# A change to a kernel

A Trainium2 kernel in raw Bass. Each change is traced through the code before it is run; then its result is given, and at the end why.

## The inputs

From the reference program:

~~~python
D_MODEL = 1024
BATCH = 1
SEQ = 256
DEPTH = 1
HEAD_DIM = 64
N_BRANCH = 4
BRANCH_WIDTH = D_MODEL // 2
SWA_HEADS = BRANCH_WIDTH // HEAD_DIM
SWA_KV_HEADS = SWA_HEADS // 4
SWA_WINDOW = 128
SWA_BLOCK = 128
CONV_CH = BRANCH_WIDTH
CONV_WIDTH = 31
FOX_HEADS = BRANCH_WIDTH // HEAD_DIM
FOX_QBLOCK = 128
FOX_FGATE_BIAS = 3.0
MOBA_HEADS = BRANCH_WIDTH // HEAD_DIM
MOBA_BLOCK = 256
MOBA_TOPK = 3
MOBA_QCHUNK = 128
D_FF = 2816
FFN_CONV_WIDTH = 3
REL_BUCKETS = 32
REL_MAX_DIST = 128
N_BIAS_HEADS = SWA_HEADS + MOBA_HEADS
EPS = 1e-6
NEG = -1e30
IN_SIZES = (
    SWA_HEADS * HEAD_DIM, SWA_KV_HEADS * HEAD_DIM, SWA_KV_HEADS * HEAD_DIM,
    2 * CONV_CH,
    FOX_HEADS * HEAD_DIM, FOX_HEADS * HEAD_DIM, FOX_HEADS * HEAD_DIM, FOX_HEADS,
    MOBA_HEADS * HEAD_DIM, MOBA_HEADS * HEAD_DIM, MOBA_HEADS * HEAD_DIM,
    N_BRANCH * D_MODEL,
)
D_IN = sum(IN_SIZES)
IN_SPLITS = tuple(int(s) for s in np.cumsum(IN_SIZES)[:-1])
CHUNK = 64
Q_BLOCK = 128
X_HEADS = 4
def setup_inputs(seed=0):
    out = dict(first_inputs(seed))
    for name, value in second_inputs(seed + 1).items():
        if name != "x":
            out[name + "_2"] = value
    return out
def setup_inputs(seed=0):
    import zlib
    import numpy as np
    out = dict(_drawn_inputs(seed))
    spreads = {}
    factors = {'sinks': 3.907,
     'lambda_k2_2': 3.256,
     'xattn_norm_g_2': 5.12,
     'mem_norm_g_2': 5.295,
     'b_gu_2': 47.185,
     'b_down_2': 54.216,
     'final_norm_g_2': 7.928,
     'ffn_norm_g_2': 6.332,
     'b_router_2': 8.0}
    for name, (base, spread) in spreads.items():
        noise = np.random.default_rng([zlib.crc32(name.encode()), seed]).standard_normal(out[name].shape)
        drawn = base * np.exp(spread * noise) if base else spread * noise
        out[name] = __import__('jax').numpy.asarray(drawn.astype(out[name].dtype))
    for name, factor in factors.items():
        out[name] = (out[name] * factor).astype(out[name].dtype)
    return out
~~~

## The kernel

This version passes the check below. Parts that the changes do not touch are left out, as marked.

~~~python
import math
from contextlib import ExitStack
import concourse.bass as bass
import numpy as np
from concourse import mybir
F32 = mybir.dt.float32
F32R = mybir.dt.float32r
I32 = mybir.dt.int32
ALU = mybir.AluOpType
ACT = mybir.ActivationFunctionType
AX = mybir.AxisListType
P = 128
S = 256
# ... lines 14 to 17 left out
BT = BR // P
HD = 64
SWA_H, KV_H = 8, 2
# ... lines 21 to 26 left out
BIAS_H = SWA_H + MOBA_H
# ... lines 28 to 37 left out
CAP = 64
BATCH = 4
OVER = S * TOPK // (CAP + 1)
TOEP = 384
# ... lines 42 to 46 left out
SLOT = 2048
RING = 4
HIGHS = 3
AREAS = 29480
SMALL = 1848
def shape_constants():
    i = np.arange(P)
    parts = {}
    parts["ident"] = np.eye(P)
    parts["flip"] = np.eye(P)[::-1]
    parts["tri"] = (i[:, None] < i[None, :])
    parts["ones"] = np.ones((P, P))
    rot = np.zeros((P, P))
    half = ROT // 2
    for head in range(P // HD):
# ... lines 62 to 64 left out
    parts["rot"] = rot
    freq = np.zeros((P, 1))
    base = (np.float32(THETA) ** (-np.arange(0, ROT, 2, dtype=np.float32) / np.float32(ROT))).astype(np.float32)
# ... lines 68 to 77 stand in the diff
    parts["chunk1"] = np.where(k // CHUNK <= q // CHUNK, 0.0, NEG)
    inv = np.zeros((P, 4 * 16))
# ... lines 80 to 85 stand in the diff
    exact = BUCKETS // 2
    nf = np.maximum(n, 1).astype(np.float32)
    large = exact + (np.log(nf / np.float32(exact)) / np.float32(math.log(MAX_DIST / exact))
                     * np.float32(BUCKETS - exact)).astype(np.int32)
    bucket = np.where(n < exact, n, np.minimum(large, BUCKETS - 1))
    for name, ok in (("diag_swa", (dist >= 0) & (dist < SWA_WINDOW)), ("diag_moba", dist >= 0)):
        e = np.zeros((P, TOEP))
        e[bucket[ok], m[ok]] = 1.0
        e[BUCKETS, ~ok] = NEG
        parts[name] = e
    where, at = {}, 0
    for name, a in parts.items():
# ... lines 98 to 100 left out
    return np.concatenate([np.asarray(a, np.float32) for a in parts.values()], axis=1), where
# ... lines 102 to 112 left out
class Done:
    def __init__(self, handle, by=1):
        self.handle, self.by, self.count, self.at = handle, by, 0, {}
    def step(self, *name):
        self.count += self.by
        if name:
            self.at[name] = self.count
        return self.handle, self.by
    def mark(self, *name):
        self.at[name] = self.count
    def last(self):
# ... lines 124 to 127 left out
    def __init__(self, engine, passed=None):
        self.engine, self.passed = engine, dict(passed or {})
    def wait_ge(self, done, value):
        if self.passed.get(done, 0) < value:
            self.passed[done] = value
            self.engine.wait_ge(done.handle, value)
class Banks:
# ... lines 135 to 141 left out
        for done, step in self.until[b]:
            q.wait_ge(*done[step])
        self.of[name] = b
    def give(self, name, *until):
        b = self.of[name]
        self.until[b] = until
        self.idle.append(b)
class Split:
    def __init__(self, hi, lo):
        self.hi, self.lo = hi, lo
    def __getitem__(self, where):
        return Split(self.hi[where], self.lo[where])
def tiles(ap, n):
    return ap.rearrange("p (n s) -> p n s", n=n)
def hybrid_moe_program(nc, a, out, const_cols):
    ctx = ExitStack()
    with ctx:
        def sem(name):
            return ctx.enter_context(nc.semaphore(name))
        pe, act, dve, pool = (Done(sem(n)) for n in ("pe_done", "act_done", "dve_done", "pool_done"))
        over_pe, over_act, over_dve = (Done(sem(n)) for n in ("over_pe_done", "over_act_done", "over_dve_done"))
        def load_sem(name):
            return Done(sem(name + "_landed"), 16)
        first_in, x_in, rest_in, rows_in, relb_in, bfg_in, sinks_in, wfc_in, lams_in, wrt_in, brt_in, pos_in = (
            load_sem(n) for n in ("first", "x", "rest", "rows", "relb", "bfg", "sinks", "wfc", "lams", "wrt", "brt", "pos"))
# ... lines 167 to 173 stand in the diff
        def rounded(name, col, n):
            return at(name + "_r", col, n, dt=F32R)
        n_const = const_cols["kept"][1]
        CONST, COLS = 0, -(-n_const // 8) * 8
# ... lines 178 to 185 left out
        AR = HIGH0 + HIGHS * SLOT
        AREAS = 53184 - AR
        const_sb = at("const_sb", CONST, n_const)
        cols_sb = at("cols_sb", COLS, 4 * P)
        x = tiles(at("x_sb", X, KT * S), KT)
        h_flat = at("h_sb", H, KT * S)
        h = tiles(h_flat, KT)
        hs = Split(tiles(rounded("h_hi", HH, KT * S), KT), tiles(rounded("h_lo", H, KT * S), KT))
# ... lines 194 to 200 stand in the diff
        sm_at = [SML]
        def small(name, n, parts=P, dt=F32):
            col = sm_at[0]
            sm_at[0] += -(-n // 8) * 8
            assert sm_at[0] <= POSI
            return at(name, col, n, parts, dt)
        def C(name, p0=0, p1=P):
# ... lines 208 to 213 stand in the diff
             ("ffn_b", a["ffn_conv_b"][0], 44), ("final_g", a["final_g"], 8)],
            [("tap0", a["ffn_conv_w"][0, 0], 44), ("tap1", a["ffn_conv_w"][0, 1], 44),
             ("attn_g", a["attn_norm_g_2"][0], 8), ("xattn_g", a["xattn_norm_g_2"][0], 8),
# ... lines 217 to 222 left out
        for t, group in enumerate(rows):
# ... lines 224 to 231 left out
        relb = small("relb", BIAS_H, BUCKETS + 1)
        bfg = small("bfg", 1, FOX_H)
        sinks, neg_sinks = small("sinks", SWA_H), small("neg_sinks", SWA_H)
        wfc = small("wfc", KT * FOX_H).rearrange("p (k n) -> p k n", k=KT)
        wfc_s = Split(small("wfc_hi", KT * FOX_H, dt=F32R).rearrange("p (k n) -> p k n", k=KT),
                      small("wfc_lo", KT * FOX_H, dt=F32R).rearrange("p (k n) -> p k n", k=KT))
# ... lines 238 to 243 stand in the diff
        zz, ez = fz[:, 0:S], fz[:, S:2 * S]
        stats = [small(f"stat{i}", 6) for i in range(8)]
        lamv, lprod = small("lamv", 4), small("lprod", HD)
        xin = at("xin", AR, 2 * D).rearrange("p (t d) -> p t d", t=TT)
        rows_sb = at("rows_sb", AR + 2048, 4 * P)
        YT = AR + 2560
        yt = tiles(at("yt", YT, 16 * S), 16)
        GATE = YT + 16 * S
        gate = tiles(at("gate", GATE, 32 * S), 32)
        diag_const = at("diag_const", GATE, 2 * TOEP)
        QKV = GATE + 32 * S
        free = [QKV]
        def area(name, n, parts=P):
# ... lines 257 to 260 left out
        def split_area(name, n, view):
# ... lines 262 to 264 left out
            assert free[0] <= AR + AREAS
            return view(full), Split(view(rounded(name + "_hi", c + n, n)), view(rounded(name + "_lo", c, n)))
        qa, qc, kc, qd, kd = (tiles(area(n, BT * S), BT) for n in ("qa", "qc", "kc", "qd", "kd"))
# ... lines 268 to 270 left out
        KINDS = ("swa", "moba", "fox")
        SCORE = free[0]
        score = {k: area(f"score_{k}", 384) for k in KINDS}
# ... lines 274 to 285 stand in the diff
            return t[p0:p0 + 2, (head % 2) * S:(head % 2 + 1) * S]
        free[0] = QKV
        MERGED = free[0]
        merged = tiles(area("merged", KT * S), KT)
        merged_s = Split(tiles(rounded("merged_hi", HH, KT * S), KT), tiles(rounded("merged_lo", MERGED, KT * S), KT))
        yt_s = Split(tiles(rounded("yt_hi", free[0], 16 * S), 16), tiles(rounded("yt_lo", YT, 16 * S), 16))
        prod = [at(f"prod{i}", AR + i * 512, 512) for i in range(4)]
        MEM = AR + AREAS - 3 * SLOT
        MEMX, MEMT, MEMN = MEM, MEM + SLOT, MEM + 2 * SLOT
        memx = at("memx", MEMX, SLOT).rearrange("p (t d) -> p t d", t=TT)
        memt, memn = tiles(at("memt", MEMT, SLOT), KT), tiles(at("memn", MEMN, SLOT), KT)
        ms = Split(tiles(rounded("memn_hi", MEMX, SLOT), KT), tiles(rounded("memn_lo", MEMN, SLOT), KT))
# ... lines 298 to 392 left out
        for n in MIX_ORDER:
            for half in range(2):
                w_br, cs = a["w_br"][0, n], slice(half * 512, (half + 1) * 512)
# ... lines 396 to 477 left out
        def tensor_program(e):
            q = Waits(e)
            def matmul(o, lhs, rhs, start, stop):
                return e.matmul(o, lhs, rhs, start=start, stop=stop, skip_group_check=True)
# ... lines 482 to 485 left out
            def turn(name, src, ready, by):
                for i in range(4):
# ... lines 488 to 490 left out
                    for j in range(2):
                        for t in range(TT):
                            last = e.transpose(b[:, j * S + t * P:j * S + (t + 1) * P],
                                               src[:, t, (2 * i + j) * P:(2 * i + j + 1) * P], ident)
                    last.then_inc(*pe.step(name, i))
# ... lines 496 to 506 left out
            def project(name, src, ready, until, n=2):
# ... lines 508 to 510 left out
                for half in range(2):
                    q.wait_ge(*dve["lo", name, half])
# ... lines 513 to 519 left out
            def project_tokens(name, src, ready, until, n=256):
# ... lines 521 to 523 left out
                for t in range(TT):
                    for k in range(KT):
                        q.wait_ge(*dve["lo", name, 2 * k // KT])
# ... lines 527 to 543 left out
            for t, r in enumerate(n_rows):
                q.wait_ge(*rows_ins[t]["rows"])
                m = e.transpose(b[:, t * P:t * P + r], rows_sb[0:r, t * P:(t + 1) * P], ident[0:r, 0:r])
            m.then_inc(*pe.step("cols"))
            banks.give("cols", (dve, "cols"))
            banks.take(q, "diag0")
            banks.take(q, "diag1")
            q.wait_ge(*relb_in["relb"])
            q.wait_ge(*rest_in["rest"])
# ... lines 553 to 560 stand in the diff
                name = ("ka", 0)
                banks.take(q, name)
                b = bank(name)
                w = Split(*(tiles(t, KT) for t in (parts_of(name).hi, parts_of(name).lo)))
                for k in range(KT):
                    q.wait_ge(*dve["lo", name, 2 * k // KT])
# ... lines 567 to 589 left out
            def scores(kind, n):
                pair, r = n // 2, slice(n % 2 * HD, (n % 2 + 1) * HD)
                name = ("scores", kind, n)
                banks.take(q, name)
                b = bank(name)
                if kind == "swa":
# ... lines 596 to 607 stand in the diff
                    q.wait_ge(*dve["kc", 1])
                    q.wait_ge(*fox_in["fox"])
                for c, qs, ks, cs in ((PARTS[0], slice(128, 256), slice(0, 256), slice(0, 256)),
                                      (PARTS[1], slice(0, 128), slice(0, 128), slice(128, 256))):
# ... lines 612 to 620 stand in the diff
                banks.take(q, name)
                b = bank(name)
                q.wait_ge(*ready)
                e.transpose(b[:, 0:128], src[:, 256:384], ident)
                e.transpose(b[:, 128:256], src[:, 0:128], ident)
                e.transpose(b[:, 256:384], src[:, 128:256], ident).then_inc(*pe.step(*name))
                banks.give(name, (act, name))
            def values(kind, n):
# ... lines 629 to 636 left out
                else:
                    vt = vd if kind == "moba" else vc
                    v = [vt[:, kb, n * HD:(n + 1) * HD] for kb in range(2)]
                    q.wait_ge(*act["vd" if kind == "moba" else "vc", 1])
# ... lines 641 to 675 left out
            for n in MIX_ORDER:
                for half in range(2):
                    name = ("br", n, half)
                    w = Split(*(tiles(t, BT) for t in (parts_of(name).hi, parts_of(name).lo)))
                    for jj in range(2):
# ... lines 681 to 683 left out
                        for j in range(2):
                            for k in range(BT):
                                q.wait_ge(*dve["lo", name, 2 * k // BT])
# ... lines 687 to 710 left out
            for i in range(FT // 2):
                w = Split(*(tiles(t, 2) for t in (parts_of(("down", i)).hi, parts_of(("down", i)).lo)))
                for kk in range(2):
                    f = 2 * i + kk
                    q.wait_ge(*dve["lo", ("down", i), kk])
# ... lines 716 to 730 left out
            def rotate(n, t, i, ready):
# ... lines 732 to 734 left out
                matmul(bank(name)[:, 0:S], C("rot"), t[:, i, :], True, True).then_inc(*pe.step(*name))
# ... lines 736 to 746 left out
            for head in range(DIFF_H):
                for m in range(2):
                    name, r = ("dscores", head, m), slice(m * HD, (m + 1) * HD)
                    banks.take(q, name)
                    q.wait_ge(*dve["rotated", "uq", head])
                    q.wait_ge(*dve["rotated", "uk", head])
# ... lines 753 to 759 stand in the diff
                project_tokens(("uv", i), hs, h_of("attn_g"), (act, ("uv", i)))
            for head in range(DIFF_H):
# ... lines 762 to 869 left out
            def pick(batch, r, into):
                q.wait_ge(*dve["sel", batch])
                for j in range(2):
                    k = 2 * r + j
                    for i, part in enumerate((ht_hi, ht_lo)):
                        for t in range(TT):
                            q.wait_ge(*((act, dve)[i][("h_tok hi", "h_tok lo")[i], t, k // 4]))
# ... lines 877 to 879 left out
            def rows_of(n):
# ... lines 881 to 884 left out
                if n:
                    q.wait_ge(*dve["slot gate", n - 1])
                matmul(b_pick[:, :], owners[0:2 * NE, 0, n:n + 1].broadcast_to([2 * NE, P]), rows_e, True, True).then_inc(
                    *pe.step("rows", n))
            def bias(n):
                if n:
                    q.wait_ge(*dve["up in", n - 1])
                q.wait_ge(*pool["bias of", n])
# ... lines 893 to 901 left out
            def turn_hidden(q, n):
                mine, acts, dves = engines_of(n)
                q.wait_ge(*dves["expert glu", n])
                if n:
                    before = engines_of(n - 1)
                    q.wait_ge(*before[1]["y hi", n - 1])
                    q.wait_ge(*before[2]["y lo", n - 1])
# ... lines 909 to 922 left out
            def scatter(q, n):
# ... lines 924 to 926 left out
                q.wait_ge(*dves["y lo", n])
# ... lines 928 to 935 left out
            for n in range(NE + 1):
# ... lines 937 to 969 left out
                if n < NE - BATCH:
                    q.wait_ge(*dve["slot gate", n])
# ... lines 972 to 974 left out
            with e.If(e.value_load(flag_sb[0:1, 0:1], min_val=0, max_val=S) > 0):
# ... lines 976 to 980 left out
                e.transpose(b_pick[0:NE, 3 * P:4 * P], T_END, ident).then_inc(*over_pe.step("table"))
# ... lines 982 to 988 left out
                matmul(b_pick[0:1, 4 * OVER:5 * OVER], C("part", 0, NE), T_OWNER, True, True).then_inc(*over_pe.step("owners"))
# ... lines 990 to 1015 left out
        def sync_program(e):
            q = Waits(e)
            e.dma_start(const_sb[:, 0:4 * P], a["consts"][:, 0:4 * P]).then_inc(*first_in.step("first"))
            e.dma_start(xin, a["x"][0].rearrange("(t p) d -> p t d", p=P)).then_inc(*x_in.step("x"))
            e.dma_start(diag_const, a["consts"][:, n_const:]).then_inc(*rest_in.step("rest"))
            e.dma_start(const_sb[:, 4 * P:], a["consts"][:, 4 * P:n_const]).then_inc(*rest_in.step("rest"))
# ... lines 1022 to 1029 left out
            def load(q, name, transfers, used_by):
                slot, until = idle.pop(0)
# ... lines 1032 to 1036 left out
                for view, src in transfers:
                    e.dma_start(view(slot_f[slot]), src).then_inc(*slot_in[slot].step("unit", name))
# ... lines 1039 to 1078 left out
        def gpsimd_program(e):
# ... lines 1080 to 1083 left out
            e.dma_start(sinks, a["sinks"][0:1, :].broadcast_to([P, SWA_H])).then_inc(*sinks_in.step("sinks"))
            e.dma_start(wfc, w_in[:, OFF["fc"]:OFF["fc"] + FOX_H].rearrange("(k p) n -> p k n", p=P)).then_inc(*wfc_in.step("wfc"))
            for i, n in enumerate(("lambda_q1_2", "lambda_k1_2", "lambda_q2_2", "lambda_k2_2")):
                e.dma_start(lams[:, i * HD:(i + 1) * HD], a[n][0:1, :].broadcast_to([P, HD])).then_inc(*lams_in.step("lams"))
            e.dma_start(wrt, a["w_router_2"][0].rearrange("(k p) n -> p k n", p=P)).then_inc(*wrt_in.step("wrt"))
            e.dma_start(brt, a["b_router_2"][0:1, :].broadcast_to([P, NE])).then_inc(*brt_in.step("brt"))
# ... lines 1090 to 1096 stand in the diff
            for n in range(FOX_H):
                e.dma_start(fox_pair(fox_rt, n)[1:2, :], ez[n:n + 1, :]).then_inc(*fox_in.step("fox"))
            q.wait_ge(*diag_out["diag"])
# ... lines 1100 to 1109 stand in the diff
            def split_branch(n):
                cs = slice(BT * n, BT * (n + 1))
                q.wait_ge(*act["branch hi", n])
                e.tensor_tensor(yt_s.lo[:, cs, :], yt[:, cs, :], yt_s.hi[:, cs, :], ALU.subtract).then_inc(
# ... lines 1114 to 1116 left out
            for i, n in enumerate(MIX_ORDER):
                if i < 3:
                    split_branch(MIX_ORDER[i + 1])
                for half in range(2):
# ... lines 1121 to 1128 left out
                    if 2 <= step < 7:
                        for k in MEM_STEPS[step - 2]:
                            q.wait_ge(*act["mem hi", k])
                            e.tensor_tensor(ms.lo[:, k, :], memn[:, k, :], ms.hi[:, k, :], ALU.subtract).then_inc(
# ... lines 1133 to 1137 left out
            def ff_split(i):
# ... lines 1139 to 1141 left out
                e.tensor_tensor(ffs.lo[:, i, :], ff[:, i, :], ffs.hi[:, i, :], ALU.subtract).then_inc(*pool.step("ff split", i))
# ... lines 1143 to 1149 left out
            for g, win in enumerate(POOL_W):
                u, o = up[:, g, :], pooled[:, g, :]
                q.wait_ge(*act["upool", g // 2])
                q.wait_ge(*pool.last())
                e.tensor_copy(two[0][:, 16:16 + S], u).then_inc(*pool.step())
                cur = 0
                for i in range(g + 1):
                    s, d = two[cur], two[1 - cur]
                    q.wait_ge(*pool.last())
# ... lines 1159 to 1161 left out
                q.wait_ge(*pool.last())
                e.tensor_scalar(o, s[:, 16:16 + S], 1.0 / win, None, ALU.mult).then_inc(*pool.step())
                q.wait_ge(*pool.last())
                e.tensor_tensor(o[:, 0:16], s[:, 16:32], C("invc")[:, g * 16:(g + 1) * 16], ALU.mult).then_inc(*pool.step())
                q.wait_ge(*pool.last())
                e.tensor_tensor(o, o, u, ALU.subtract).then_inc(*pool.step("pooled", g))
# ... lines 1168 to 1180 left out
            q.wait_ge(*act["bias hi"])
            for c in range(2):
                rs = slice((2 * c + 1) * NE, (2 * c + 2) * NE)
                if c:
                    q.wait_ge(*pool.last())
                e.tensor_tensor(bias_r[rs, :], bias_in[rs, :], bias_r[rs, :], ALU.subtract).then_inc(*pool.step("bias lo"))
            q.wait_ge(*act["owners"])
            q.wait_ge(*pool["bias lo"])
            for n in range(NE):
                if n >= 2:
                    q.wait_ge(*pe["gu", n - 2, 0])
                e.tensor_copy(bias_of[n % 2].rearrange("p (c s) -> p c s", c=2),
                              owners[:, :, n:n + 1].broadcast_to([P, 2, CAP])).then_inc(*pool.step("bias of", n))
        def scalar_program(e):
            q = Waits(e)
            split_done = [0]
            def af(o, i, f, **k):
                return e.activation(o, i, f, **k)
            def ahead(name, more=2):
                for u in split_order[split_done[0]:split_at[name] + more + 1]:
# ... lines 1201 to 1205 left out
                    for half in range(2):
                        cs = slice(half * 1024, (half + 1) * 1024)
                        af(hi[:, cs], full[:, cs], ACT.Copy).then_inc(*act.step("hi", u, half))
            def sqrt_table():
                af(spare[0:1, 0:1], ones[0:1, 0:1], ACT.Sqrt).then_inc(*act.step())
            def evac(name, dst, src, step, scale=None):
                q.wait_ge(*pe[step])
                if scale is None:
                    af(dst, src, ACT.Copy).then_inc(*act.step(*name))
                else:
                    af(dst, src, ACT.Copy, scale=scale).then_inc(*act.step(*name))
# ... lines 1217 to 1222 left out
            def root(norm, eps, over):
# ... lines 1224 to 1227 left out
                af(rstd, bank((norm, "sums"))[:, 0:S], ACT.Sqrt, bias=eps_col[eps]).then_inc(*act.step("root", norm))
            def round_h(norm, dst=None):
                for k in range(KT):
                    q.wait_ge(*dve["h", norm, k])
                    af(hs.hi[:, k, :], h[:, k, :], ACT.Copy).then_inc(*act.step("h hi", norm, k))
            def memory_unit(i):
                name = ("ckv", i)
                ahead(name)
                if i < 4:
                    evac(name, ck[:, 2 * i:2 * i + 2, :], two_of(name), name)
                else:
                    evac(name, cv[:, :, (i - 4) * 256:(i - 3) * 256], two_of(name), name)
            q.wait_ge(*first_in["first"])
            for i in (1, 3):
                evac(("x", i), x[:, 2 * i:2 * i + 2, :], two_of(("x", i)), ("x", i))
            for i in (1, 3):
                squares("ln1_g", h, x, i, act["x", i])
            sqrt_table()
# ... lines 1246 to 1251 stand in the diff
                q.wait_ge(*pe[name])
                if c >= 2:
                    q.wait_ge(*dve["glu", c - 2])
                af(th_conv[c % 2], two_of(name)[:, 1, :], ACT.Tanh, scale=0.5).then_inc(*act.step("conv tanh", c))
            for i in range(2):
                ahead(("qa", i))
                evac(("qa", i), qa[:, 2 * i:2 * i + 2, :], two_of(("qa", i)), ("qa", i), HD ** -0.5)
            q.wait_ge(*wfc_in["wfc"])
            af(wfc_s.hi, wfc, ACT.Copy).then_inc(*act.step("wfc hi"))
            q.wait_ge(*dve["forget abs"])
            af(ez, ez, ACT.Exp, scale=-1.0).then_inc(*act.step())
            q.wait_ge(*act.last())
            af(ez, ez, ACT.Ln, bias=1.0).then_inc(*act.step("forget log"))
# ... lines 1265 to 1274 left out
            def exponents(kind, n):
# ... lines 1276 to 1279 left out
                for i, c in enumerate(PARTS):
                    af(score[kind][:, c], b[:, c], ACT.Exp, bias=st[:, i:i + 1], accum_out=st[:, 2 + i:3 + i]).then_inc(
                        *act.step("exp", kind, n))
                if kind == "swa":
                    head = head_of(kind, n)
                    af(st[:, 4:6], st[:, 0:2], ACT.Exp, bias=sinks[:, head:head + 1]).then_inc(*act.step("sink exp", n))
            def gates(i):
# ... lines 1287 to 1289 left out
                q.wait_ge(*dve["half bias"])
# ... lines 1291 to 1293 left out
            def conv_norm(s):
# ... lines 1295 to 1298 left out
                elif s == 18:
                    q.wait_ge(*pe["conv variance"])
                    af(mean_sb, bank("conv variance")[:, 0:S], ACT.Sqrt, bias=eps_col[EPS1]).then_inc(*act.step("conv root"))
# ... lines 1302 to 1318 left out
            def round_branch(n):
                cs = slice(BT * n, BT * (n + 1))
                q.wait_ge(*dve["branch", n])
                af(yt_s.hi[:, cs, :], yt[:, cs, :], ACT.Copy).then_inc(*act.step("branch hi", n))
            def memory_step(i):
# ... lines 1324 to 1329 left out
                else:
# ... lines 1331 to 1333 left out
                    for k in MEM_STEPS[i - 2]:
                        q.wait_ge(*dve["h", "mem_g", k])
                        af(ms.hi[:, k, :], memn[:, k, :], ACT.Copy).then_inc(*act.step("mem hi", k))
            round_branch(MIX_ORDER[0])
            step = 0
            for i, n in enumerate(MIX_ORDER):
                if i < 3:
                    round_branch(MIX_ORDER[i + 1])
                for half in range(2):
                    ahead(("br", n, half))
                    if i == 3:
                        for jj in range(2):
                            p = 2 * half + jj
                            q.wait_ge(*dve["merged", n, half, jj])
                            af(merged_s.hi[:, 2 * p:2 * p + 2, :], merged[:, 2 * p:2 * p + 2, :], ACT.Copy).then_inc(
# ... lines 1349 to 1378 left out
            for i in range(FT):
# ... lines 1380 to 1385 left out
                for j in range(2):
                    f = j * FT + i
                    af(uf[i % 3][:, j, :], two_of(name)[:, j, :], ACT.Identity, bias=col("ffn_b", f), scale=col("tap2", f)).then_inc(
# ... lines 1389 to 1418 left out
            for head in range(DIFF_H):
                for m in range(2):
# ... lines 1421 to 1424 left out
                    for i, c in enumerate(PARTS):
                        af(dmap(head, m)[:, c], b[:, c], ACT.Exp, bias=st[:, i:i + 1], accum_out=st[:, 2 + i:3 + i]).then_inc(
# ... lines 1427 to 1436 left out
            for g in range(BT):
# ... lines 1438 to 1440 left out
                af(mix_s.hi[:, g, :], mix[:, g, :], ACT.Copy).then_inc(*act.step("mix hi", g))
            for head in range(DIFF_H):
                q.wait_ge(*pe["dsquares", head])
                af(rot_tmp[head], bank(("dsquares", head))[:, 0:S], ACT.Sqrt, bias=eps_col[EPS2]).then_inc(*act.step("droot", head))
            for head in range(DIFF_H):
                q.wait_ge(*dve["dheads normed", head])
                af(mix_s.hi[:, BT + head, :], mix[:, BT + head, :], ACT.Copy).then_inc(*act.step("mix hi", BT + head))
# ... lines 1448 to 1457 left out
            for two_heads in ((0, 1), (2, 3)):
# ... lines 1459 to 1472 left out
                for head in two_heads:
                    q.wait_ge(*dve["cheads", head])
                    af(mix_s.hi[:, 2 * head:2 * head + 2, :], co[:, 2 * head:2 * head + 2, :], ACT.Copy).then_inc(
# ... lines 1476 to 1489 left out
            af(owners, C("owners").rearrange("p (c n) -> p c n", c=2), ACT.Copy).then_inc(*act.step("owners"))
            q.wait_ge(*bias_landed["bias"])
            af(bias_r, bias_in, ACT.Copy).then_inc(*act.step("bias hi"))
            b_gate, b_up, b_down, b_pick = (bank("b " + n) for n in ("gate", "up", "down", "pick"))
            def chosen(batch, r, src):
                q.wait_ge(*pe["pick", batch, r])
                af(xg[batch % 2][:, 2 * r:2 * r + 2, :], tiles(src[:, :], 2), ACT.Copy).then_inc(*act.step("xg", batch, r))
# ... lines 1497 to 1500 left out
            def hidden(q, n):
                pes, mine, dves = engines_of(n)
                q.wait_ge(*pes["hT", n])
                af(hbT, b_down[:, :], ACT.Copy).then_inc(*mine.step("hbT", n))
            def weighted(q, n):
                pes, mine, dves = engines_of(n)
                q.wait_ge(*pes["dn", n, 3])
                q.wait_ge(*dves["slot gate", n])
                af(y_hi, b_down[:, :], ACT.Copy, scale=gate_s[:, n % 4:n % 4 + 1]).then_inc(*mine.step("y hi", n))
# ... lines 1510 to 1522 left out
            with e.If(e.value_load(flag_sb[0:1, 0:1], min_val=0, max_val=S) > 0):
                o = Waits(e, q.passed)
                for n in range(NE, NE + OVER):
                    o.wait_ge(*over_pe["pick", n])
                    af(xg[0][:, :, 0:CAP], tiles(b_pick[:, :], KT), ACT.Copy).then_inc(*over_act.step("xg", n))
                    o.wait_ge(*over_pe["selT", n])
                    af(seT[n % 2], b_pick[:, 0:S], ACT.Copy).then_inc(*over_act.step("seT", n))
# ... lines 1530 to 1536 left out
            for t in range(TT):
                q.wait_ge(*act["out squares", t])
                af(scal[:, 8 + t:9 + t], scal[:, 8 + t:9 + t], ACT.Sqrt, bias=eps_col[EPS2]).then_inc(*act.step("out root", t))
        def vector_program(e):
            q = Waits(e)
            split_done = [0]
            def tt(o, i, j, op):
                return e.tensor_tensor(o, i, j, op)
# ... lines 1545 to 1550 left out
            def own():
                q.wait_ge(*dve.last())
            def ahead(name, more=2):
                for u in split_order[split_done[0]:split_at[name] + more + 1]:
                    split_done[0] += 1
                    hi, full, lo = high_r[split_at[u] % HIGHS], full_of(u), parts_of(u).lo
                    for half in range(2):
                        cs = slice(half * 1024, (half + 1) * 1024)
                        q.wait_ge(*act["hi", u, half])
                        tt(lo[:, cs], full[:, cs], hi[:, cs], ALU.subtract).then_inc(*dve.step("lo", u, half))
            def two_of(name):
                return tiles(bank(name)[:, :], 2)
            def evac(name, dst, src, step):
                q.wait_ge(*pe[step])
                e.tensor_copy(dst, src).then_inc(*dve.step(*name))
# ... lines 1566 to 1569 left out
            def apply(norm, src, dst, lo=None, steps=None):
                for k in range(KT + 2) if steps is None else steps:
# ... lines 1572 to 1577 left out
                    if lo is not None and k >= 2:
                        q.wait_ge(*act["h hi", norm, k - 2])
                        tt(lo[:, k - 2, :], dst[:, k - 2, :], hs.hi[:, k - 2, :], ALU.subtract).then_inc(
# ... lines 1581 to 1591 left out
            for t, r in enumerate(n_rows):
                e.tensor_copy(cols_sb[:, t * P:t * P + r], bank("cols")[:, t * P:t * P + r]).then_inc(*dve.step("cols"))
            own()
            ts(col("subln"), col("subln"), 1.0 - LAM_INIT, ALU.mult).then_inc(*dve.step())
            ts(cols_sb[:, cw0:cw0 + CONV_W * BT], cols_sb[:, cw0:cw0 + CONV_W * BT], 0.5, ALU.mult).then_inc(*dve.step("cols scaled"))
            q.wait_ge(*act["x", 3])
# ... lines 1598 to 1605 stand in the diff
            e.memset(glu[:, :, 0:PAD], 0.0).then_inc(*dve.step())
            for c in range(BT):
                name = ("ub", c)
                ahead(name)
                q.wait_ge(*act["conv tanh", c])
                stt(glu[:, c, PAD:PAD + S], th_conv[c % 2], 1.0, two_of(name)[:, 0, :], ALU.add, ALU.mult).then_inc(
# ... lines 1612 to 1622 left out
            def conv_step(s):
# ... lines 1624 to 1627 left out
                elif s == 16:
# ... lines 1629 to 1631 left out
                    tt(conv, conv, mean_sb.rearrange("p (o s) -> p o s", o=1).broadcast_to([P, BT, S]), ALU.subtract).then_inc(
# ... lines 1633 to 1636 left out
                elif s in (19, 20, 21, 22):
                    c = s - 19
                    if c == 0:
                        own()
                        tt(conv, conv, mean_sb.rearrange("p (o s) -> p o s", o=1).broadcast_to([P, BT, S]), ALU.mult).then_inc(
# ... lines 1642 to 1654 left out
            tt(wfc_s.lo, wfc, wfc_s.hi, ALU.subtract).then_inc(*dve.step("wfc split"))
# ... lines 1656 to 1663 left out
            stt(ez, zz, 0.0, ez, ALU.min, ALU.subtract).then_inc(*dve.step())
# ... lines 1665 to 1679 left out
            def softmax(kind, n):
                b, st, sc = bank(("scores", kind, n)), stat_of(kind, n), score[kind]
                nm, sm = st[:, 0:2], st[:, 2:4]
                q.wait_ge(*pe["scores", kind, n])
                for i, c in enumerate(PARTS):
                    e.tensor_reduce(nm[:, i:i + 1], b[:, c], AX.X, ALU.max, negate=True).then_inc(*dve.step("maxima", kind, n))
                if kind == "swa":
# ... lines 1687 to 1690 left out
                    tt(sm, sm, st[:, 4:6], ALU.add).then_inc(*dve.step())
# ... lines 1692 to 1722 left out
            for i, n in enumerate(MIX_ORDER):
                for half in range(2):
                    ahead(("br", n, half))
                    for jj in range(2):
# ... lines 1727 to 1735 left out
                        stt(tiles(prod[p], 2), g, 1.0, two_of(mixed), ALU.add, ALU.mult).then_inc(*dve.step(*mixed))
                        if i == 3:
                            own()
                            tt(merged[:, d0:d0 + 2, :], merged[:, d0:d0 + 2, :], tiles(prod[p], 2), ALU.add).then_inc(
                                *dve.step("merged", n, half, jj))
                            q.wait_ge(*act["merged hi", d0 // 2])
                            tt(merged_s.lo[:, d0:d0 + 2, :], merged[:, d0:d0 + 2, :], merged_s.hi[:, d0:d0 + 2, :],
                               ALU.subtract).then_inc(*dve.step("merged split", d0 // 2))
# ... lines 1744 to 1750 left out
            for i in range(2):
                own()
                tt(lprod, lams[:, 2 * i * HD:(2 * i + 1) * HD], lams[:, (2 * i + 1) * HD:(2 * i + 2) * HD], ALU.mult).then_inc(
# ... lines 1754 to 1757 left out
            tt(lamv[:, 2:3], lamv[:, 0:1], lamv[:, 1:2], ALU.subtract).then_inc(*dve.step())
# ... lines 1759 to 1763 left out
            ts(posf, posf, C("freq"), ALU.mult).then_inc(*dve.step())
# ... lines 1765 to 1768 left out
            ts(turns, turns, magic, ALU.subtract).then_inc(*dve.step())
# ... lines 1770 to 1776 left out
            tt(cosine, cosine, cosine, ALU.mult).then_inc(*dve.step())
            own()
            ts(cosine, cosine, -2.0, ALU.mult, 1.0, ALU.add).then_inc(*dve.step("cosine"))
            def add_residual(w, norm, scale=None):
                after_all(q, NORM_START[norm])
                for i in range(4):
# ... lines 1783 to 1785 left out
                    if scale is None:
                        tt(xs, two_of((w, i)), xs, ALU.add).then_inc(*dve.step("residual", w, i))
# ... lines 1788 to 1797 left out
            def ff_product(i):
# ... lines 1799 to 1802 left out
                tt(ff[:, i, :], th_ff[i % 2], t[:, 1, :], ALU.mult).then_inc(*dve.step("ff", i))
# ... lines 1804 to 1832 left out
            def rotate(n, t, i):
                tmp_ = rot_tmp[i]
                q.wait_ge(*pe["rot", n, i])
                tt(t[:, i, :], t[:, i, :], cosine, ALU.mult).then_inc(*dve.step())
                if n == "uk":
                    q.wait_ge(*dve["rotated", "uq", i])
                tt(tmp_, bank(("rot", n, i))[:, 0:S], sine, ALU.mult).then_inc(*dve.step("rot", n, i))
                own()
                tt(t[:, i, :], t[:, i, :], tmp_, ALU.add).then_inc(*dve.step("rotated", n, i))
# ... lines 1842 to 1856 left out
            for head in range(DIFF_H):
# ... lines 1858 to 1868 left out
                for i, c in enumerate(PARTS):
# ... lines 1870 to 1872 left out
                    stt(e0[:, c], e0[:, c], s0[:, i:i + 1], e1[:, c], ALU.mult, ALU.subtract).then_inc(*dve.step("difference", head))
# ... lines 1874 to 1881 left out
            for g in range(BT):
                q.wait_ge(*act["mix hi", g])
                tt(mix_s.lo[:, g, :], mix[:, g, :], mix_s.hi[:, g, :], ALU.subtract).then_inc(*dve.step("mix split", g))
# ... lines 1885 to 1890 left out
            for head in range(DIFF_H):
                k = BT + head
                q.wait_ge(*act["mix hi", k])
                tt(mix_s.lo[:, k, :], mix[:, k, :], mix_s.hi[:, k, :], ALU.subtract).then_inc(*dve.step("mix split", k))
# ... lines 1895 to 1902 left out
            for two_heads in ((0, 1), (2, 3)):
# ... lines 1904 to 1916 left out
                for head in two_heads:
# ... lines 1918 to 1920 left out
                    tt(mix_s.lo[:, 2 * head:2 * head + 2, :], co[:, 2 * head:2 * head + 2, :], mix_s.hi[:, 2 * head:2 * head + 2, :],
                       ALU.subtract).then_inc(*dve.step("co split", head))
# ... lines 1923 to 1940 left out
            tt(shift_x, logit, spread(top8[:, :, 0:1]), ALU.subtract).then_inc(*dve.step("shifted"))
            tt(mask, logit, least, ALU.is_gt).then_inc(*dve.step("above"))
# ... lines 1943 to 1955 left out
            def low_h(c):
                for t in range(TT):
                    part = slice(c * 512, (c + 1) * 512)
# ... lines 1959 to 2096 left out
            for t in range(TT):
                for c in range(2):
                    cs = slice(c * 512, (c + 1) * 512)
# ... lines 2100 to 2138 left out
def kernel(**inputs):
# ... lines 2140 to 2142 left out
    consts, const_cols = shape_constants()
# ... lines 2144 to 2152 left out
~~~

## The check

Each version is built for the chip and then run in the instruction-level simulator with its race detector on. The run must end, and the outputs must be finite and agree with the reference within bounds. A version can fail by a data race, a semaphore race, a deadlock, NaN or inf, wrong values, a read of memory that it has not written, or a refusal by the build. The simulator fills memory that was never written with NaN and refuses most reads of bytes that still belong to an earlier tile. The race detector takes semaphore waits and drains, with what follows from them, as order. Queue order serves between TensorE's matmuls and transposes, except in the row-tile case below; on another engine it does not order a compute instruction's write after an earlier compute instruction's read, whatever the distance. It also counts as data races, when nothing orders them, two engines on one PSUM bank and 32-partition quadrant, reads included; two matmuls from different row tiles of one tiling mode into one bank and quadrant; and two Pool instructions in which different Q7 cores both read or both write the same 16 partitions, the cores being counted from each operand's start partition. A wait on an engine's compute instruction covers its earlier compute instructions. Most reads of SBUF or PSUM bytes last written under another tensor's name are refused, padding included.

## Change 1, to the kernel above

~~~diff
--- before.py
+++ after.py
@@ -68,10 +68,7 @@
     for p in range(P):
         if p % HD < ROT:
             freq[p, 0] = base[(p % HD) % half]
-    parts["freq"] = freq
     parts["iota2"] = np.tile(np.arange(CAP), (P, 2))
-    parts["part"] = i[:, None]
-    parts["slot"] = i[:, None] % CAP
     parts["owners"] = np.concatenate([(i[:, None] // 64 == c) & (i[:, None] % NE == np.arange(NE)) for c in range(2)], axis=1)
     q, k = P + i[:, None], np.arange(S)[None, :]
     parts["causal"] = np.where(k <= q, 0.0, NEG)
@@ -80,6 +77,10 @@
     for g, w in enumerate(POOL_W):
         inv[:, g * 16:(g + 1) * 16] = 1.0 / np.minimum(np.arange(16) + 1, w)
     parts["invc"] = inv
+    parts["freq"] = freq
+    parts["part"] = i[:, None]
+    parts["slot"] = i[:, None] % CAP
+    parts["pad"] = np.zeros((P, 5))
     m = np.arange(TOEP)
     dist = 2 * P - 1 - m
     n = np.maximum(dist, 0)
@@ -167,7 +168,7 @@
         diag_out, fox_in, mem_in, bias_landed, bdn_in, fg_in, out_stored = (
             load_sem(n) for n in ("diag", "fox", "mem", "bias", "bdn", "fg", "out"))
         rows_ins = [rows_in] + [load_sem(f"rows{i}") for i in (1, 2, 3)]
-        toep_in = [load_sem(f"toep{i}") for i in range(8)]
+        toep_in = [load_sem(f"toep{i}") for i in range(4)]
         BASE = -(-nc.sbuf_base // 64) * 64
         def at(name, col, n, parts=P, dt=F32):
             return nc.alloc_sbuf_tensor_at(name, [parts, n], dt, offset=BASE + 4 * col)[:, :]
@@ -194,7 +195,7 @@
         rstd, mean_sb = at("rstd", RSTD, S), at("mean", RSTD + S, S)
         pos_i, flag_sb = at("pos_i", POSI, S, dt=I32), at("flag_sb", POSI + S, 32, dt=I32)
         bank_t = [ctx.enter_context(nc.psum_tensor(f"bank{i}", [P, 512], F32)) for i in range(8)]
-        diag_dram = nc.dram_tensor("diag_dram", (BIAS_H, TOEP), F32).ap()
+        diag_dram = nc.dram_tensor("diag_dram", (2, BIAS_H, TOEP), F32R).ap()
         banks = Banks()
         def bank(name):
             return bank_t[banks.of.get(name, 0)]
@@ -208,6 +209,8 @@
             c, w = const_cols[name]
             return const_sb[p0:p1, c:c + w]
         ident, ones = C("ident"), C("ones")
+        flip_r = rounded("flip", const_cols["flip"][0], P)
+        masks_r = rounded("masks", const_cols["causal"][0], 2 * S)
         rows = [
             [("ln1_g", a["ln1_g"][0], 8), ("b_gate", a["b_gate"][0], 32), ("conv_b", a["conv_b"][0], 4),
              ("conv_ln_g", a["conv_ln_g"][0], 4), ("conv_ln_b", a["conv_ln_b"][0], 4), ("ln2_g", a["ln2_g"][0], 8),
@@ -238,6 +241,7 @@
         lams = small("lams", 4 * HD)
         wrt = small("wrt", KT * NE).rearrange("p (k n) -> p k n", k=KT)
         brt = small("brt", NE)
+        ident_r = small("ident_r", P, dt=F32R)
         spare, half_b = small("spare", 1), small("half_b", 32)
         eps_col = {EPS1: small("eps1", 1), EPS2: small("eps2", 1)}
         fz = small("forget_z", 2 * S, FOX_H)
@@ -274,12 +278,13 @@
         PROB = free[0]
         prob = {k: area(f"prob_{k}", 384) for k in KINDS}
         fox_l, fox_rt = area("fox_l", 2 * S), area("fox_rt", 2 * S)
-        diag_sb = [at(f"diag{i}", SCORE + i * TOEP, TOEP)[0:n, :] for i, n in enumerate((SWA_H, MOBA_H))]
+        diag_s = [Split(*(rounded(f"diag_{part}{i}", SCORE + (2 * i + j) * TOEP, TOEP)[0:SWA_H, :]
+                          for j, part in enumerate(("hi", "lo")))) for i in range(2)]
         PAD = CONV_W - 1
         glu = area("glu", BT * (PAD + S)).rearrange("p (n s) -> p n s", n=BT)
         conv = tiles(area("conv", BT * S), BT)
-        th_conv = [at(f"th_conv{i}", PROB + i * S, S) for i in range(2)]
-        toep = [at(f"toep{i}", AR + i * S, S) for i in range(8)]
+        th_conv = [at(f"th_conv{i}", PROB + TOEP + i * S, S) for i in range(2)]
+        toep = [rounded(f"toep{i}", AR + i * 2 * S, 2 * S) for i in range(4)]
         conv_sq = glu[:, :, 0:S]
         def fox_pair(t, head):
             p0 = 32 * (head // 2)
@@ -553,8 +558,8 @@
             matmul(bank("diag0")[0:SWA_H, 0:TOEP], relb[:, 0:SWA_H], diag_const[0:BUCKETS + 1, 0:TOEP], True, True)
             matmul(bank("diag1")[0:MOBA_H, 0:TOEP], relb[:, SWA_H:BIAS_H], diag_const[0:BUCKETS + 1, TOEP:], True, True).then_inc(
                 *pe.step("diag"))
-            banks.give("diag0", (dve, ("diag", 0)))
-            banks.give("diag1", (dve, ("diag", 1)))
+            banks.give("diag0", (act, ("diag hi", 0)), (dve, ("diag", 0)))
+            banks.give("diag1", (act, ("diag hi", 1)), (dve, ("diag", 1)))
             for c in range(BT):
                 project(("ub", c), hs, h_of("ln1_g"), (dve, ("glu", c)))
             def ka_and_va():
@@ -596,12 +601,12 @@
                     qt, kt = qa[r, pair, :], ka[r, :]
                     q.wait_ge(*act["qa", 1])
                     q.wait_ge(*dve["ka"])
-                    q.wait_ge(*toep_in[2 * n % 8]["toep", 2 * n])
+                    q.wait_ge(*toep_in[2 * n % 4]["toep", 2 * n])
                 elif kind == "moba":
                     qt, kt = qd[r, pair, :], kd[r, pair, :]
                     q.wait_ge(*act["qd", 1])
                     q.wait_ge(*dve["kd", 1])
-                    q.wait_ge(*toep_in[(2 * n + 1) % 8]["toep", 2 * n + 1])
+                    q.wait_ge(*toep_in[(2 * n + 1) % 4]["toep", 2 * n + 1])
                 else:
                     qt, kt = qc[r, pair, :], kc[r, pair, :]
                     q.wait_ge(*act["qc", 1])
@@ -612,9 +617,13 @@
                     matmul(b[:, c], qt[:, qs], kt[:, ks], True, False)
                     if kind == "fox":
                         matmul(b[:, c], fox_pair(fox_l, n)[:, qs], fox_pair(fox_rt, n)[:, ks], False, False)
-                        m = matmul(b[:, c], ident, C("causal")[:, cs], False, True)
+                        q.wait_ge(*act["masks"])
+                        m = matmul(b[:, c], ident_r, masks_r[:, 0:S][:, cs], False, True)
                     else:
-                        m = matmul(b[:, c], C("flip"), toep[(2 * n + (kind == "moba")) % 8][:, cs], False, True)
+                        bias = tiles(toep[(2 * n + (kind == "moba")) % 4], 2)
+                        q.wait_ge(*act["masks"])
+                        matmul(b[:, c], flip_r, bias[:, 0, cs], False, False)
+                        m = matmul(b[:, c], flip_r, bias[:, 1, cs], False, True)
                 m.then_inc(*pe.step(*name))
                 banks.give(name, (act, ("exp", kind, n)))
             def turn_probs(name, src, ready):
@@ -753,7 +762,7 @@
                     for c, qs, ks, cs in ((PARTS[0], slice(128, 256), slice(0, 256), slice(0, 256)),
                                           (PARTS[1], slice(0, 128), slice(0, 128), slice(128, 256))):
                         matmul(bank(name)[:, c], uq[r, head, qs], uk[r, head, ks], True, False)
-                        last = matmul(bank(name)[:, c], ident, C("chunk1")[:, cs], False, True)
+                        last = matmul(bank(name)[:, c], ident_r, masks_r[:, S:2 * S][:, cs], False, True)
                     last.then_inc(*pe.step(*name))
                     banks.give(name, (act, ("dexp", head, m)))
             for i in range(2):
@@ -1090,7 +1099,8 @@
             e.dma_start(pos_i, a["positions_2"][0:1, :].broadcast_to([P, S])).then_inc(*pos_in.step("pos"))
             for i in range(2):
                 q.wait_ge(*dve["diag", i])
-                e.dma_start(diag_dram[i * SWA_H:(i + 1) * SWA_H, :], diag_sb[i]).then_inc(*diag_out.step("diag"))
+                for j, part in enumerate((diag_s[i].hi, diag_s[i].lo)):
+                    e.dma_start(diag_dram[j, i * SWA_H:(i + 1) * SWA_H, :], part).then_inc(*diag_out.step("diag"))
             q.wait_ge(*dve["forget rows"])
             for n in range(FOX_H):
                 e.dma_start(fox_pair(fox_l, n)[0:1, :], zz[n:n + 1, :]).then_inc(*fox_in.step("fox"))
@@ -1100,10 +1110,10 @@
             q.wait_ge(*pe["x", 3])
             for n in range(16):
                 kind, head = (SWA, MOBA)[n % 2], head_of((SWA, MOBA)[n % 2], n // 2) + SWA_H * (n % 2)
-                if n >= 8:
-                    q.wait_ge(*pe["scores", kind, n // 2 - 4])
-                src = bass.AP(diag_dram.tensor, head * TOEP, [[1, P], [1, S]])
-                e.dma_start(toep[n % 8], src).then_inc(*toep_in[n % 8].step("toep", n))
+                if n >= 4:
+                    q.wait_ge(*pe["scores", kind, n // 2 - 2])
+                src = bass.AP(diag_dram.tensor, head * TOEP, [[1, P], [BIAS_H * TOEP, 2], [1, S]])
+                e.dma_start(tiles(toep[n % 4], 2), src).then_inc(*toep_in[n % 4].step("toep", n))
             pool.mark("attention end")
             after_all(q, "attention end")
             e.dma_start(memx, a["mem_2"][0].rearrange("(t p) d -> p t d", p=P)).then_inc(*mem_in.step("mem"))
@@ -1246,6 +1256,11 @@
             root("ln1_g", EPS1, None)
             round_h("ln1_g")
             ahead(("ub", 0), 0)
+            for i in range(2):
+                evac(("diag hi", i), diag_s[i].hi, bank(f"diag{i}")[0:SWA_H, 0:TOEP], "diag")
+            af(masks_r, const_sb[:, const_cols["causal"][0]:const_cols["causal"][0] + 2 * S], ACT.Copy).then_inc(*act.step())
+            af(flip_r, C("flip"), ACT.Copy).then_inc(*act.step())
+            af(ident_r, ident, ACT.Copy).then_inc(*act.step("masks"))
             for c in range(BT):
                 name = ("ub", c)
                 ahead(name)
@@ -1598,8 +1613,8 @@
             apply("ln1_g", x, h, hs.lo)
             ahead(("ub", 0), 0)
             for i in range(2):
-                q.wait_ge(*pe["diag"])
-                e.tensor_copy(diag_sb[i], bank(f"diag{i}")[0:(SWA_H, MOBA_H)[i], 0:TOEP]).then_inc(*dve.step("diag", i))
+                q.wait_ge(*act["diag hi", i])
+                tt(diag_s[i].lo, bank(f"diag{i}")[0:SWA_H, 0:TOEP], diag_s[i].hi, ALU.subtract).then_inc(*dve.step("diag", i))
             q.wait_ge(*sinks_in["sinks"])
             ts(neg_sinks, sinks, -1.0, ALU.mult).then_inc(*dve.step())
             ts(half_b, cols_sb[:, col_at["b_gate"]:col_at["b_gate"] + 32], 0.5, ALU.mult).then_inc(*dve.step("half bias"))
~~~

### Trace

1. Hunks in order.
 - Constants: `freq`, `part` and `slot` move behind `invc`, with a five-column `pad`.
 - `toep_in` goes from 8 semaphores to 4.
 - `diag_dram` becomes (2, BIAS_H, TOEP) in F32R.
 - `flip_r` and `masks_r` are F32R names over columns of `const_sb`; `ident_r` takes 128 columns of the small area.
 - `diag_s` has four tiles of 384 columns from SCORE; `th_conv` moves to PROB + TOEP; `toep` has four tiles of 512.
 - PE: `diag0`/`diag1` are given back after ACT and DVE; toep indices are modulo 4; bias and mask matmuls use F32R; `dscores` likewise.
 - Pool: four diag stores; toep loads with ring 4.
 - ACT: two evacuations and three roundings are added. DVE: a subtract replaces the copy.

2. Constant columns. The new order is ident 0, flip 128, tri 256, ones 384, rot 512, iota2 640 (width 128), owners 768. The slices `(2 * c + 1) * NE` on 128 partitions point to NE = 32, so owners is 64 wide and causal starts at 832. `chunk1` is the next part, at 1088, so `masks_r` over 2 * S columns from causal covers exactly both. Then invc is at 1344, freq 1408, part 1409, slot 1410, pad 1411 to 1416. Old n_const was 1411, rounded to 1416 for COLS; new n_const is 1416. COLS does not move. The first load, `const_sb[:, 0:4 * P]`, still holds ident, flip, tri and ones. Readers go by name through `C`.

3. Are the aliased names written before they are read? `af(flip_r, C("flip"), ...)` reads const_sb bytes and writes the same bytes as `flip_r`, element on element. ACT has waited on `first_in["first"]` for flip. For the masks it waits on `pe["diag"]` in `evac`, and PE waited on `rest_in["rest"]` before that matmul; both rest loads share that name, so the value is the last one. After rounding, the printed readers use `masks_r[:, 0:S]`, `masks_r[:, S:2 * S]` and `flip_r`; no printed line still reads `C("causal")`, `C("chunk1")` or `C("flip")`. A reader in an omitted line cannot be judged. PE waits `act["masks"]`, the step on `ident_r`, the last of the three, which covers the earlier two. `dscores` has no wait of its own, but PE passed that value in `scores`.

4. Small area. `ident_r` adds 128 columns. Printed smalls: relb 16, bfg 8, sinks pair 16, wfc three times 64 = 192, lams 256, wrt 256, brt 32, ident_r 128, spare 8, half_b 32, eps 16, fz 512, stats 64, lamv and lprod 72. That is 1608 against `SMALL = 1848`, if POSI lies SMALL behind SML; that line is left out. No overflow shows.

5. Diag production. PE issues both diag matmuls and increments `diag`. ACT: `evac(("diag hi", i), ...)` waits for it and reads partitions 0 to 7 of each bank. DVE waits `act["diag hi", i]` before reading bank i. While DVE reads bank diag0, ACT may read diag1, which is another bank; two engines on one bank and quadrant are thus kept apart. The subtract has one PSUM input and one SBUF input, within the rule the Trainium skill gives on its PSUM page. Output is 8 by 384 F32R in SBUF, legal.

6. Does the new ACT wait close a cycle? ACT sits there after `root`, `round_h` and `ahead(("ub", 0), 0)`. PE's diag matmuls need relb, rest and banks; they come before the `ub` projections. DVE reaches the subtract after `apply` and its own `ahead`, whose `hi` steps ACT issued earlier. ACT never waits on `dve["diag", i]`. The banks given back need act and dve steps that both follow PE's diag. No cycle.

7. Diag stores. `q.wait_ge(*dve["diag", i])` covers the lo half and, since DVE waited for ACT, the hi half. Stores go to `diag_dram[j, 8i:8i+8, :]`. Four stores bring diag_out to 64, and the wait for its last value needs all of them, so sharing one semaphore does no harm. The Trainium skill, on its DMA page, says a float32r destination always casts and that casting belongs to GpSimd; these stores and the toep loads are issued by Pool, so this holds.

8. Toep loads. Source element is head * 384 + part * 6144 + p + s. The largest is 5760 + 6144 + 127 + 255 = 12286, below 12288. Destination is [128, 2, 256], partitions in dim 0. Region AR to AR + 2048, the same as eight tiles of 256, behind `pe["x", 3]`, the last reader of `xin`.

9. Ring. n = 4: slot 0, waits swa scores 0, whose tile was n = 0. n = 5: slot 1, moba 0, tile n = 1. n = 9: moba 2, tile n = 5. n = 15: slot 3, moba 5, tile n = 11. PE waits on `toep_in[2 * n % 4]["toep", 2 * n]`, the matching semaphore; each has one load in flight because the prior one was consumed. Could PE stall for ever? swa 3 (n = 6) sits behind the load n = 5, which waits for moba 0. An issue order with swa three heads ahead of moba 0 would hang; the loop that calls `scores` is left out. `KINDS` and the alternating loads fit an interleaved order.

10. Overlaps of diag tiles. From SCORE: hi0 on score_swa, lo0 on score_moba, hi1 on score_fox, lo1 on prob_swa. Could the first fox `exp` overwrite hi1 while its store still reads? Of the DMAs, fox scores wait only on `fox_in`, and Pool issues those before waiting on diag_out. If a swa score precedes the fox one on PE, toep 0 comes after diag_out, and the order carries through PE to ACT. The call order is unseen again; no printed line puts fox first.

11. `th_conv` now spans PROB + 384 to PROB + 896, inside prob_moba and prob_fox, beside lo1 without touching it. Its DVE reads in `glu` precede the step `forget rows`, which Pool awaits before the fox and toep loads; later prob writes depend on those loads. This is ordered.

12. Matmuls. `flip_r` with `bias[:, 0, cs]` and `bias[:, 1, cs]` are F32R on both sides, shapes 128 by 128 or 256, start False, stop on the last. The local name `bias` in `scores` does not disturb the later `def bias`. Hi plus lo restores the table's precision; the masks are 0 and about -1e30, where rounding is harmless.

13. Weighing. The riskiest new access is score_fox over `diag_hi1`, closed by `q.wait_ge(*diag_out["diag"])` through toep 0 when swa leads. The ring of 4 rests on the same unseen order, and the small area's bound on a left-out line. No printed line leads to a failure, so the forecast is a pass.

Verdict before the run: it passes the check (chance of passing: 80 in 100).

### Result

The version passed the check. It also gave the right result on a Trainium2 chip.

## Why change 1 passed

A near version failed with a data race:

~~~text
RaceCondition: Single-core race (core 0)
WRITE(th_conv0_115) without proper synchronization with prior op READ(diag_lo1_r_112) that updates diag_landed to 64, but this WRITE only waited on diag_landed >= 0. The prior op is SDMA packets on SWDGE queue 0 (qPoolDynamic) engines 0,1,2,3,4,5,6,7 (#14 on engine 0).
Prior Instruction I-2536 :  PL DMACopy out=[dt.float32r@diag_dram_set+9216:[[384, 8], [1, 384]]] in=[dt.float32r@diag_lo1_r_112_set:[[384, 8], [1, 384]]] queue=qPoolDynamic mode=Copy oob_is_err=True cce_op=AluOpType.bypass single_packet=False ant_dge_precooked=False  update:S[diag_landed]+=16
[cut]
~~~

From that version to this one:

~~~diff
--- before.py
+++ after.py
@@ -284,5 +284,5 @@
         glu = area("glu", BT * (PAD + S)).rearrange("p (n s) -> p n s", n=BT)
         conv = tiles(area("conv", BT * S), BT)
-        th_conv = [at(f"th_conv{i}", PROB + i * S, S) for i in range(2)]
+        th_conv = [at(f"th_conv{i}", PROB + TOEP + i * S, S) for i in range(2)]
         toep = [rounded(f"toep{i}", AR + i * 2 * S, 2 * S) for i in range(4)]
         conv_sq = glu[:, :, 0:S]
~~~

Splitting the diag table doubles its staging space. `SCORE + (2 * i + j) * TOEP` puts hi0, lo0, hi1 and lo1 at SCORE + 0, 384, 768 and 1152. Three score areas of 384 end at PROB, so `diag_lo1` fills the first 384 columns from PROB. The older table ended at SCORE + 768, clear of `th_conv` at PROB.

In the near version `th_conv0`, at PROB to PROB + 256, lay on `diag_lo1`. Pool's fourth store reads `diag_lo1` into `diag_dram` at 9216 = 6144 + 8 * 384 and brings `diag_landed` to 64. The Tanh into `th_conv[c % 2]` waits for its matmul, not for that store: the message gives "only waited on diag_landed >= 0". `th_conv1`, at PROB + 256 to 512, shared its first 128 columns with `diag_lo1`; likely a second pair, not run alone.

`PROB + TOEP + i * S` starts at PROB + 384, exactly where `diag_lo1` ends, and stops at PROB + 896, inside the 1152 columns of the prob areas. No wait is needed because no byte is shared. The rule comes from the task's check and the message: an engine's write must be ordered after a DMA's earlier read of the same bytes.

The trace in hindsight. The forecast was right. Step 11 decided it: `th_conv` spans PROB + 384 to PROB + 896, "beside lo1 without touching it", and step 10 had placed lo1 on `prob_swa`. The trace still ranked `score_fox` over `diag_hi1` as the riskiest access; the near run shows that `th_conv` against `diag_lo1` was the nearer break. 

Steps 9 and 10 rested on the left-out call order of `scores`; the pass settles, for the simulator, that the ring of 4 neither hangs nor races and that the fox scores do not overtake the `diag_hi1` store. Step 4's small area rested on left-out lines and was accepted by the build. Step 11's later prob writes also rested partly on unseen lines.

To carry over. When a staging tile grows over areas that other tiles reuse, recompute each tile's column range; where a range now meets a tile written by another engine, look for a wait on the DMA that still reads the staged bytes, or check that the ranges are disjoint.
